# A change to a kernel

A Trainium2 kernel in Tile. Each change is traced through the code before it is run; then its result is given, and at the end why.

## The inputs

From the reference program:

~~~python
D_MODEL = 1024
BATCH = 1
SEQ = 1024
DEPTH = 1
SSM_D_INNER = D_MODEL
SSM_HEAD_DIM = 64
SSM_HEADS = SSM_D_INNER // SSM_HEAD_DIM
SSM_GROUPS = 4
SSM_D_STATE = 128
SSM_CONV = 4
SSM_CHUNK = 128
SSM_CONV_DIM = SSM_D_INNER + 2 * SSM_GROUPS * SSM_D_STATE
SB_HEAD_DIM = 128
SB_HEADS = 4
SB_QBLK = 128
NSA_HEAD_DIM = 64
NSA_Q_HEADS = 8
NSA_KV_HEADS = 2
CMP_STRIDE = 16
CMP_LEN = 2 * CMP_STRIDE
SEL_BLOCK = 64
N_SEL = 8
WINDOW = 512
NSA_QBLK = 32
D_FF = 11 * D_MODEL // 4
FFN_CONV = 3
NORM_EPS = 1e-6
NEG = -1e30
BIG = 1e30
IN_SPLIT_SIZES = (SSM_D_INNER, SSM_CONV_DIM, SSM_HEADS, 3 * SB_HEADS * SB_HEAD_DIM,
                  NSA_Q_HEADS * NSA_HEAD_DIM, 6 * NSA_KV_HEADS * NSA_HEAD_DIM, 3 * NSA_Q_HEADS, 3 * D_MODEL)
D_IN = sum(IN_SPLIT_SIZES)
kernel_name = "hybrid_ssd_stickbreak_nsa_block"
~~~

The reference program's inputs, by name, type and shape:

~~~text
x: float32 [1, 1024, 1024]
pre_mix_norm: float32 [1, 1024]
w_in: float32 [1, 1024, 9000]
ssm_conv_w: float32 [1, 4, 2048]
ssm_conv_b: float32 [1, 2048]
ssm_dt_bias: float32 [1, 16]
ssm_a_log: float32 [1, 16]
ssm_d: float32 [1, 16]
ssm_norm: float32 [1, 1024]
cmp_pos_k: float32 [1, 32, 64]
cmp_w1_k: float32 [1, 2048, 64]
cmp_w2_k: float32 [1, 64, 64]
cmp_pos_v: float32 [1, 32, 64]
cmp_w1_v: float32 [1, 2048, 64]
cmp_w2_v: float32 [1, 64, 64]
w_br_ssm: float32 [1, 1024, 1024]
w_br_sb: float32 [1, 512, 1024]
w_br_nsa: float32 [1, 512, 1024]
w_out: float32 [1, 1024, 1024]
post_mix_norm: float32 [1, 1024]
pre_ffn_norm: float32 [1, 1024]
ffn_w_up: float32 [1, 1024, 5632]
ffn_conv_w: float32 [1, 3, 5632]
ffn_conv_b: float32 [1, 5632]
ffn_w_down: float32 [1, 2816, 1024]
post_ffn_norm: float32 [1, 1024]
~~~

## The kernel

This version passes the check below. Parts that the changes do not touch are left out, as marked.

~~~python
import itertools
from contextlib import ExitStack
import numpy as np
import concourse.bass as bass
import concourse.tile as tile
from concourse import mybir
from concourse._compat import with_exitstack
F32 = mybir.dt.float32
R32 = mybir.dt.float32r
BF = mybir.dt.bfloat16
AF = mybir.ActivationFunctionType
OP = mybir.AluOpType
AX = mybir.AxisListType.X
PSUM = bass.MemoryType.PSUM
DRAM = bass.MemoryType.DRAM
T = 1024
DM = 1024
EPS = 1e-6
NEG = -1e30
# ... lines 20 to 22 left out
PV_PRE, PV_FFN, PV_SSM, PV_D, PV_CW, PV_CB, PV_FW, PV_FB, PV_PM, PV_PF = np.cumsum(
    [0, 8, 8, 8, 8, 64, 16, 132, 44, 8]).tolist()
PV_N = PV_PF + 8
C_ID, C_TI, C_MD, C_ME, C_TS, C_NT, C_NO = [128 * i for i in range(7)]
# ... lines 27 to 42 left out
    aug = np.zeros((2, 64, T), f)
# ... lines 44 to 64 left out
    add = np.where(valid, np.where(forced, f(1e30), f(0)), f(NEG)).astype(f)
# ... lines 66 to 69 left out
def layout(a):
# ... lines 71 to 92 left out
    wfm = units(w, np.concatenate(cols))
# ... lines 94 to 110 left out
    up = g["ffn_w_up"]
    dn = g["ffn_w_down"]
    dns = [units(dn[c * 128:(c + n) * 128], ar(DM)) for c, n in DOWN]
    out.update(
        xT=np.ascontiguousarray(x.T), wfm=wfm, pv=np.ascontiguousarray(pv),
# ... lines 116 to 118 left out
        w1=np.ascontiguousarray(np.stack([g["cmp_w1_k"], g["cmp_w1_v"]]).reshape(2, 32, 64, 64)
                                .transpose(0, 2, 1, 3)),
        w2=np.ascontiguousarray(np.stack([g["cmp_w2_k"], g["cmp_w2_v"]])),
        wb_ssm=units(g["w_br_ssm"], ar(DM)), wb_sb=units(g["w_br_sb"], ar(DM)),
        wb_nsa=units(g["w_br_nsa"], ar(DM)), wo=units(g["w_out"], ar(DM)),
# ... lines 124 to 141 stand in the diff
    dram = ctx.enter_context(tc.tile_pool(name="scratch", reuse_waits="tile", bufs=1, space=DRAM))
    wp = ctx.enter_context(tc.tile_pool(name="w", reuse_waits="tile", bufs=1))
    TABLE = "natural_log_exp_and_others"
    nc.scalar.preload_act_table_set(TABLE)
    tab = cp.tile([128, C_N], F32, name="tab")
    pv = cp.tile([128, PV_N], F32, name="pv")
    ones = cp.tile([128, 128], F32, name="ones")
    V.memset(ones, 1.0)
    ident = tab[:, C_ID:C_ID + 128]
    tri_i = tab[:, C_TI:C_TI + 128]
    rtab = cp.tile([128, 384], R32, name="rtab")
    tri_s_r, neg_tri_r, neg_one_r = [rtab[:, 128 * i:128 * (i + 1)] for i in range(3)]
    def rsqrt_mean(r, v, ps, n):
        V.tensor_scalar(v, ps, 1.0 / n, EPS, op0=OP.mult, op1=OP.add)
        act(r, v, AF.Ln)
        act(r, r, AF.Exp, scale=-0.5)
        V.tensor_tensor(v, v, r, op=OP.mult)
        V.tensor_tensor(v, v, r, op=OP.mult)
        V.tensor_scalar(v, v, -0.5, 1.5, op0=OP.mult, op1=OP.add)
        V.tensor_tensor(r, r, v, op=OP.mult)
    def sigmoid(dst, src):
        act(dst, src, AF.Exp, scale=-1.0)
        act(dst, dst, AF.Ln, bias=1.0)
        act(dst, dst, AF.Exp, scale=-1.0)
    def pvc(base, i, n=1):
        return pv[:, base + i:base + i + n]
    scr = {}
    def scratch(name, shape):
        scr[name] = dram.tile(shape, F32, name=name, tag=name)
        return scr[name]
    y_d = scratch("y_d", [16 * 128, T])
    g_d = scratch("g_d", [24 * 128, T])
# ... lines 174 to 187 stand in the diff
        out = []
        for h in halves:
            ps = pool.tile([128, 512], F32, name="dense", tag="dense")
            for k in range(nk):
                s = slice(k * 128, (k + 1) * 128)
                for a, b in ((hi, 0), (hi, 1), (lo, 0)):
# ... lines 194 to 199 stand in the diff
        n = len(taps) - 1
        act(o[:, hs(h)], ps, AF.Identity, bias=bias, scale=taps[0])
        if h == 0:
            V.tensor_copy(halo[:, :n], ps[:, 512 - n:])
        for d in range(1, n + 1):
            V.scalar_tensor_tensor(o[:, h * 512 + d:(h + 1) * 512], ps[:, :512 - d], taps[d],
                                   o[:, h * 512 + d:(h + 1) * 512], op0=OP.mult, op1=OP.add)
            if h == 1:
                V.scalar_tensor_tensor(o[:, 512:512 + d], halo[:, n - d:n], taps[d], o[:, 512:512 + d],
                                       op0=OP.mult, op1=OP.add)
# ... lines 210 to 213 left out
    psd = st1.enter_context(tc.tile_pool(name="psd", reuse_waits="tile", bufs=2, space=PSUM))
    psa = st1.enter_context(tc.tile_pool(name="psa", reuse_waits="tile", bufs=1, space=PSUM))
    def h_rhs(k, h):
        s = slice(h * 512, (h + 1) * 512)
        return h_hi[:, k, s], h_lo[:, k, s]
    PS_BUFS = dict(s=2, t=2, o=1, b=1)
    def ps_(tag, dt=F32):
        return psa.tile([128, 512], dt, name="ps_" + tag, tag=tag, bufs=PS_BUFS[tag])
    def ps_s():
        return ps_("s")
    def ps_t():
# ... lines 225 to 232 stand in the diff
    tmw = start.enter_context(tc.tile_pool(name="tm_w", side="right", reuse_waits="tile", bufs=1))
    n1 = ExitStack()
    n1p = n1.enter_context(tc.tile_pool(name="n1", side="right", reuse_waits="tile", bufs=1))
    def load_x(h):
        xs = []
        for k in range(8):
            x = n1p.tile([128, 512], F32, name=f"x{k}", bufs=2)
            nc.sync.dma_start(x, A["xT"][k * 128:(k + 1) * 128, hs(h)])
            xs.append(x)
        return xs
    def norm(h, xs):
        ps = psd.tile([128, 512], F32, name="dense", tag="dense")
        for k in range(8):
            sq = n1p.tile([128, 512], F32, name="sq", bufs=2)
# ... lines 247 to 255 left out
    def load_tm(ci):
        ws = []
        n = 2 * (TM_CHUNKS[ci][1] - TM_CHUNKS[ci][0])
        for p in range(4):
            raw = tmw.tile([128, 592], F32, name="traw", bufs=2)[:, :n]
            nc.sync.dma_start(raw, A[f"wtm{ci}"][p])
            hi = tmw.tile([128, 592], R32, name="thi", bufs=4)[:, :n]
            lo = tmw.tile([128, 592], R32, name="tlo", bufs=4)[:, :n]
# ... lines 264 to 272 left out
    nc.sync.dma_start(tab, A["c_tab"])
    norm(1, xs[1])
    n1.close()
    V.tensor_copy(rtab, tab[:, C_TS:C_TS + 384])
    U_CMP, U_SB, U_SSM, U_GATE = 0, 2, 14, 38
    def unit_steps(u, evict):
        w = load_w(A["wfm"][u], 1024)
        for h in range(2):
# ... lines 281 to 286 stand in the diff
        def take(self, n):
            for _ in itertools.islice(self.g, n):
                pass
        def rest(self):
# ... lines 291 to 307 stand in the diff
    nsa_stage(nc, tc, nsa, locals(), start)
    nsa.close()
    sb = ExitStack()
    sb_stage(nc, tc, sb, locals())
    sb.close()
# ... lines 313 to 322 left out
def nsa_stage(nc, tc, es, env, start):
    E = L(env)
    A, act, V, P, mm, tr, fl = E.A, E.act, E.V, E.P, E.mm, E.tr, E.fl
    ident, ps_s, ps_t, ps_o, ps_b, ps_tb = E.ident, E.ps_s, E.ps_t, E.ps_o, E.ps_b, E.ps_tb
    kp = es.enter_context(tc.tile_pool(name="nsa_k", reuse_waits="tile", bufs=1))
    qtm = kp.tile([128, 8, 512], F32, name="qtm")
    V1 = kp.tile([128, 8, 2, 2, 65], F32, name="V1")
    sg = kp.tile([128, 8, 24], F32, name="sg")
    KC = [kp.tile([128, 128], F32, name=f"KC{g}") for g in range(2)]
    VC = [kp.tile([128, 128], F32, name=f"VC{g}") for g in range(2)]
# ... lines 333 to 346 left out
    wk = early.enter_context(tc.tile_pool(name="nsa_w", side="right", reuse_waits="tile", bufs=1))
# ... lines 348 to 388 left out
        def evict(h, ps):
            for b in range(2):
                V.tensor_tensor(kk[b][:, :, h * 32:(h + 1) * 32], ps.rearrange("p (c l) -> p l c", l=16),
                                pos[:, s, b * 16:(b + 1) * 16, None].to_broadcast([128, 16, 32]), op=OP.add)
        for _ in E.unit_steps(E.U_CMP + s, evict):
# ... lines 394 to 401 left out
        pt = ps_b()
# ... lines 403 to 424 left out
    kg = es.enter_context(tc.tile_pool(name="nsa_kg", reuse_waits="tile", bufs=1))
    K1s = [[kg.tile([128, T], R32, name=f"K1_{g}_{a}") for a in range(2)] for g in range(2)]
    K2s = [[kg.tile([128, T], R32, name=f"K2_{g}_{a}") for a in range(2)] for g in range(2)]
# ... lines 428 to 432 left out
    def keys(g):
        K1, K2 = K1s[g], K2s[g]
# ... lines 435 to 453 left out
    nc.sync.dma_start(hv, bass.AP(tensor=A["hv"].tensor, offset=A["hv"].offset, ap=[[0, 128], [16, 2], [1, 16]]))
    dz = wk.tile([128, 8, 16], F32, name="dz")
    V.tensor_tensor(dz, dtr[:, :, 0:16], hv[:, 0:1, :].to_broadcast([128, 8, 16]), op=OP.add)
    da = wk.tile([128, 8, 16], F32, name="da")
    act(da, dz, AF.Abs)
    act(da, da, AF.Exp, scale=-1.0)
    act(da, da, AF.Ln, bias=1.0)
# ... lines 461 to 473 stand in the diff
    start.close()
    wk = es.enter_context(tc.tile_pool(name="nsa_q", reuse_waits="tile", bufs=2))
    def compressed(g, i):
        qs = qtm[:, i, g * 256:(g + 1) * 256]
        pq = ps_b()
        for a in range(2):
# ... lines 480 to 485 stand in the diff
        bias = wk.tile([128, 256], F32, name="cbias")
        nc.sync.dma_start(bias, A["c_bias"][g * 8 + i])
        p = wk.tile([128, 4, 64], F32, name="cp")
        pf = p.rearrange("p h n -> p (h n)")
        V.tensor_tensor(pf, ps, bias, op=OP.add)
        m4 = wk.tile([128, 8], F32, name="m4")
        V.tensor_reduce(m4[:, :4], p, axis=AX, op=OP.max)
        V.tensor_tensor(p, p, m4[:, :4, None].to_broadcast([128, 4, 64]), op=OP.subtract)
        act(pf, pf, AF.Exp)
        V.tensor_reduce(m4[:, 4:8], p, axis=AX, op=OP.add)
# ... lines 496 to 499 left out
        aug = wk.tile([128, 4, 32], BF, name="aug", bufs=3)
        P.memset(aug, 0.0)
        P.tensor_copy(aug[:, :, 0:3], qa[:, i, g * 4:(g + 1) * 4, :])
        if i >= 4:
            imp = wk.tile([128, 64], F32, name="imp")
            V.tensor_reduce(imp, p.rearrange("p h n -> p n h"), axis=AX, op=OP.add)
            im = wk.tile([128, 16], F32, name="im")
            iv = imp.rearrange("p (b r) -> p b r", r=4)
            V.tensor_reduce(im, iv, axis=AX, op=OP.add)
            V.tensor_tensor(im[:, 0:15], im[:, 0:15], iv[:, 1:16, 0], op=OP.add)
            V.tensor_tensor(im, im, fa[:, i, 0, :], op=OP.mult)
            V.tensor_tensor(im, im, fa[:, i, 1, :], op=OP.add)
            top = wk.tile([128, 8], F32, name="top")
            V.max(top, im)
            left = wk.tile([128, 16], F32, name="left")
# ... lines 515 to 536 stand in the diff
            tr(p1[:, h * 128:(h + 1) * 128], qd[:, h].rearrange("p a d -> p (a d)"), ident)
# ... lines 538 to 553 stand in the diff
                parts = [(lo, hi)] if hi - lo <= 512 else [(lo, lo + (hi - lo) // 256 * 128),
                                                          (lo + (hi - lo) // 256 * 128, hi)]
                for n, (c0, c1) in enumerate(parts):
                    pm = ps_t()
                    w = c1 - c0
                    edge = a == 1 and i >= 4 and c0 == lo
                    last = c1 == hi
                    mm(pm[:, :w], Q1[0:96, h * 128:(h + 1) * 128], K1[a][0:96, c0:c1], start=True,
                       stop=not (edge or last))
                    if edge:
                        mm(pm[:, 0:128], ident_b, mask_e, start=False, stop=not last)
# ... lines 565 to 570 stand in the diff
        MM = wk.tile([128, 4, 32], BF, name="MM")
        P.memset(MM, 0.0)
# ... lines 573 to 594 stand in the diff
                                channel_multiplier=-1)
            elif a == 1 and kb == i - 4:
# ... lines 597 to 660 stand in the diff
    A, act, V, P, mm, tr, fl = E.A, E.act, E.V, E.P, E.mm, E.tr, E.fl
    ident, ps_s, ps_t, ps_o, ps_b = E.ident, E.ps_s, E.ps_t, E.ps_o, E.ps_b
    hd = es.enter_context(tc.tile_pool(name="sb_h", reuse_waits="tile", bufs=2))
    wk = es.enter_context(tc.tile_pool(name="sb_w", reuse_waits="tile", bufs=2))
    def project(h, res):
        q_hi = hd.tile([128, T], R32, name="q_hi")
        q_lo = hd.tile([128, T], R32, name="q_lo")
        k_hi = hd.tile([128, T], R32, name="k_hi")
        k_lo = hd.tile([128, T], R32, name="k_lo")
        v = hd.tile([128, 8, 128], F32, name="v")
        res.extend((q_hi, q_lo, k_hi, k_lo, v))
# ... lines 672 to 679 left out
        def ev_v(c, ps):
            vT = hd.tile([128, 512], F32, name="vT")
            act(vT, ps, AF.Copy)
            pt = E.psd.tile([128, 512], F32, name="dense", tag="dense")
# ... lines 684 to 689 left out
    def chain(h, c, ps_z, ps_out, q_hi, q_lo, k_hi, k_lo, v):
        def tl(nm, dt=F32, bufs=None):
            return wk.tile([128, 512], dt, name=nm, tag=f"{nm}{c}", bufs=bufs)
        po = ps_out()
# ... lines 694 to 696 left out
        for kb in range(top, -1, -1):
            j = kb - 4 * c
            c0 = min(max(j, 0) * 128, 256)
            qs = slice(c * 512 + c0, (c + 1) * 512)
            ks = slice(kb * 128, (kb + 1) * 128)
            dg = slice(c0, (j + 1) * 128)
            def strict(x):
                if j >= 0:
                    P.affine_select(x[:, dg], x[:, dg], pattern=[[1, (j + 1) * 128 - c0]], compare_op=OP.is_ge,
                                    fill=0.0, base=c0 - 128 * j - 1, channel_multiplier=-1)
            pz = ps_z()
# ... lines 708 to 723 left out
            if kb > 0:
                if kb == top:
                    P.memset(R[:, :c0], 0.0)
                    P.tensor_copy(R[:, c0:], a[:, c0:])
                else:
                    P.tensor_tensor(R[:, c0:], R[:, c0:], a[:, c0:], op=OP.add)
                Rs = (tl("r_hi", R32), tl("r_lo", R32))
                act(Rs[0], R, AF.Copy)
                V.tensor_tensor(Rs[1], R, fl(Rs[0]), op=OP.subtract)
            yield
            act(a[:, c0:], pz[:, c0:], AF.Exp)
# ... lines 735 to 741 stand in the diff
        gens = [chain(h, 1, ps_s, ps_o, *qkv), chain(h, 0, ps_t, ps_b, *qkv)]
        n = m = 0
        while gens:
            for x in list(gens):
                if len(gens) == 2 and x is gens[1] and n % 2:
                    continue
                if next(x, 0) == 0:
                    gens.remove(x)
                m += 1
                if m % SB_FILL == 0:
                    fill.take(1)
            n += 1
    st = [[] for _ in range(4)]
    E.Fill(project(0, st[0])).rest()
    g0, g1 = N_GATES
    cut = [g0 + (g1 - g0) * n // 4 for n in range(5)]
    for h in range(4):
        more = [project(h + 1, st[h + 1])] if h < 3 else []
        fill = E.Fill(*more, E.gates(cut[h], cut[h + 1]))
        attend(h, fill, *st[h])
        fill.rest()
def ssd_stage(nc, tc, es, env):
    E = L(env)
    A, act, V, P, mm, tr, fl = E.A, E.act, E.V, E.P, E.mm, E.tr, E.fl
    ident, ps_s, ps_t, ps_o, ps_b, pvc = E.ident, E.ps_s, E.ps_t, E.ps_o, E.ps_b, E.pvc
# ... lines 767 to 772 stand in the diff
    def project(q, res):
        for u in range(6):
            o = gi.tile([128, T], F32, name=f"ssm{u}")
            res.append(o)
            if u < 4:
                cu = q * 4 + u
                halo = wk.tile([128, 4], F32, name="halo")
            def evict(h, ps):
                x = o[:, E.hs(h)]
                if u < 4:
                    E.conv(o, h, ps, [pvc(PV_CW, 4 * cu + 3 - d) for d in range(4)], pvc(PV_CB, cu), halo)
                tmp = wk.tile([128, 512], F32, name="ssm_t")
                silu(x, x if u < 4 else ps, tmp)
            yield from E.unit_steps(E.U_SSM + 6 * q + u, evict)
    def scan(q, fill, x0, x1, B, C, z0, z1):
# ... lines 788 to 790 left out
        hs = slice(4 * q, 4 * q + 4)
        tb = tri_i[:, None, :].to_broadcast([128, 4, 128])
        def front(c):
# ... lines 794 to 801 left out
            pt = ps_t()
# ... lines 803 to 809 left out
            cb = wk.tile([128, 128], F32, name="cb")
            V.tensor_tensor(cb, pt[:, 384:512], tri_i, op=OP.mult)
            W = wk.tile([128, 4, 128], F32, name="W")
# ... lines 813 to 820 left out
        def back(c, cs, xdt, W, Bt, xe):
# ... lines 822 to 827 left out
            if c < 7:
# ... lines 829 to 832 left out
                else:
                    V.tensor_tensor(state, state, E.eend[:, c, hs, None].to_broadcast([128, 4, 64]), op=OP.mult)
                    V.tensor_tensor(sf, sf, pst, op=OP.add)
            po = ps_o()
            for h in range(4):
                o = po[(h % 2) * 64:(h % 2 + 1) * 64, (h // 2) * 128:(h // 2 + 1) * 128]
                mm(o, xdt[:, h, :], W[:, h, :], start=h < 2, stop=c == 0, skip_group_check=True)
            if c > 0:
# ... lines 841 to 847 stand in the diff
        st = front(0)
# ... lines 849 to 855 stand in the diff
            act(zs[n], xs[n], AF.Square)
        P.tensor_tensor(z0, z0, z1, op=OP.add)
        for h in range(2):
            s = slice(h * 512, (h + 1) * 512)
            ps = ps_s()
            mm(ps, E.ones, z0[:, s], start=True, stop=True)
            E.rsqrt_mean(z1[:, s], z0[:, s], ps, 256)
        for n in range(2):
            V.scalar_tensor_tensor(xs[n], xs[n], pvc(PV_SSM, 2 * q + n), z1, op0=OP.mult, op1=OP.mult)
            r0 = (2 * q + n) * 128
            nc.sync.dma_start(E.y_d[r0:r0 + 128, :], xs[n])
# ... lines 867 to 878 stand in the diff
    load_w, fm_unit = E.load_w, E.fm_unit
# ... lines 880 to 887 stand in the diff
    hs = E.hs
    br = ExitStack()
    yp = br.enter_context(tc.tile_pool(name="y", reuse_waits="tile", bufs=9))
    bt = br.enter_context(tc.tile_pool(name="br", reuse_waits="tile", bufs=2))
    def load_y(k):
        raw = bt.tile([128, T], F32, name="yraw")
        nc.sync.dma_start(raw, E.y_d[k * 128:(k + 1) * 128, :])
        hi = yp.tile([128, T], R32, name="yhi")
        lo = yp.tile([128, T], R32, name="ylo")
        act(hi, raw, AF.Copy)
        V.tensor_tensor(lo, raw, fl(hi), op=OP.subtract)
        return hi, lo
    part = {}
    for n, (br_i, k0, nk, src) in enumerate(((2, 12, 4, "wb_nsa"), (1, 8, 4, "wb_sb"), (0, 0, 8, "wb_ssm"))):
        ys = [load_y(k0 + k) for k in range(nk)]
        for j in range(8):
            pss = fm_unit(psd, load_w(A[src][j], nk * 128), lambda k, h: [y[:, hs(h)] for y in ys[k]], nk)
            e = bt.tile([128, T], F32, name="ge")
            nc.sync.dma_start(e, E.g_d[(br_i * 8 + j) * 128:(br_i * 8 + j + 1) * 128, :])
            for h in range(2):
# ... lines 908 to 914 left out
                elif n == 2:
                    P.tensor_tensor(b, part[h, j], b, op=OP.add)
                    hi, lo = mix[h, j] = hi_t(), lo_t()
                    act(hi, b, AF.Copy)
                    V.tensor_tensor(lo, b, fl(hi), op=OP.subtract)
    br.close()
    op = ExitStack()
    ow = op.enter_context(tc.tile_pool(name="ow", reuse_waits="tile", bufs=2))
    for h in range(2):
        o = ow.tile([128, 8, 512], F32, name="o")
        ss = ow.tile([128, 512], F32, name="oss")
        def sumsq(j, src):
            if j == 0:
                act(ss, src, AF.Square)
# ... lines 929 to 935 stand in the diff
            r = ow.tile([128, 512], F32, name="orstd")
            E.rsqrt_mean(r, ss, ps, DM)
            return r
        for j in range(8):
            ps, = fm_unit(psd, load_w(A["wo"][j], 1024), lambda k, _: mix[h, k], 8, halves=(h,))
            act(o[:, j, :], ps, AF.Copy)
# ... lines 942 to 1000 stand in the diff
            for k in range(nf):
                for n, (a, b) in enumerate(((hi, 0), (hi, 1), (lo, 0))):
                    mm(ps[:, :W], a[:, k * 128:(k + 1) * 128], ms[k][b][:, s], start=k == 0 and n == 0,
# ... lines 1004 to 1024 stand in the diff
    arrays = layout(inputs)
    arrays.update(consts())
    nc = bacc.Bacc("TRN2", target_bir_lowering=False, num_devices=1)
# ... lines 1028 to 1034 stand in the diff
~~~

## The check

Each version is built for the chip and then run in the instruction-level simulator with its race detector on. The run must end, and the outputs must be finite and agree with the reference within bounds. A version can fail by a data race, a semaphore race, a deadlock, NaN or inf, wrong values, a read of memory that it has not written, or a refusal by the build. The simulator fills memory that was never written with NaN and refuses most reads of bytes that still belong to an earlier tile. Tile gives a tile its slot at its first write; tiles of one tag take their slots in the order in which the code first writes them, while other ready work may be reordered; a deadlock over slots is found when the kernel is built. The race detector takes semaphore waits and drains, with what follows from them, as order. Queue order serves between TensorE's matmuls and transposes, except in the row-tile case below; on another engine it does not order a compute instruction's write after an earlier compute instruction's read, whatever the distance. It also counts as data races, when nothing orders them, two engines on one PSUM bank and 32-partition quadrant, reads included; two matmuls from different row tiles of one tiling mode into one bank and quadrant; and two Pool instructions in which different Q7 cores both read or both write the same 16 partitions, the cores being counted from each operand's start partition. A wait on an engine's compute instruction covers its earlier compute instructions. Most reads of SBUF or PSUM bytes last written under another tensor's name are refused, padding included.

## Change 1, to the kernel above

~~~diff
--- before.py
+++ after.py
@@ -124,18 +124,28 @@
         wup=units(up, fch), **{f"wdn{i}": d for i, d in enumerate(dns)})
     return out
 TM_CHUNKS = [(0, 256), (256, 512), (512, 768), (768, 1064)]
-DOWN = [(0, 4), (4, 4), (8, 4), (12, 4), (16, 4), (20, 2)]
-N_GATES = (12, 17)
-NSA_FILL = (2, 2, 2, 2, 2, 1, 1, 0)
+DOWN = [(0, 4), (4, 4), (8, 4), (12, 4), (16, 2), (18, 4)]
+LAST = [(0, 512), (512, 768), (768, 1024)]
+N_GATES = (9, 14)
+NSA_FILL = (2, 0)
+NSA_SLOTS = 9
+NSA_LAG = 2
 SB_FILL = 3
 SSD_FILL = 2
+SSD_LAST = 4
+SSD_GATES = 4
 @with_exitstack
 def trunk(ctx: ExitStack, tc: tile.TileContext, A: dict, outT: bass.AP, dbg=None):
     nc = tc.nc
     act = nc.scalar.activation
     V, P = nc.vector, nc.gpsimd
-    mm = nc.tensor.matmul
-    tr = nc.tensor.transpose
+    in_order = [False]
+    def pe(f):
+        def g(*a, **k):
+            i = f(*a, **k)
+            return tc.keep_in_program_order(i) if in_order[0] else i
+        return g
+    mm, tr = pe(nc.tensor.matmul), pe(nc.tensor.transpose)
     def fl(ap):
         return ap.bitcast(F32)
     cp = ctx.enter_context(tc.tile_pool(name="const", reuse_waits="tile", bufs=1))
@@ -174,14 +184,12 @@
     x1_d = scratch("x1_d", [DM, T])
     if dbg is not None:
         dbg.update(scr)
-    def load_w(src, n, bufs=2, pool=None, raws=2):
-        pool = pool or wp
-        raw = pool.tile([128, n], F32, name="wraw", bufs=raws)
+    def load_w(src, n, tiles=None):
+        raw = wp.tile([128, n], F32, name="wraw", bufs=2)
         nc.sync.dma_start(raw, src)
-        hi = pool.tile([128, n], R32, name="whi", bufs=bufs)
-        lo = pool.tile([128, n], R32, name="wlo", bufs=bufs)
+        hi, lo = tiles or (wp.tile([128, n], R32, name="whi", bufs=2), wp.tile([128, n], R32, name="wlo", bufs=2))
         act(hi, raw, AF.Copy)
-        P.tensor_tensor(lo, raw, fl(hi), op=OP.subtract)
+        (V if tiles else P).tensor_tensor(lo, raw, fl(hi), op=OP.subtract)
         return hi, lo
     def fm_unit(pool, w, rhs, nk, halves=(0, 1)):
         hi, lo = w
@@ -194,6 +202,15 @@
                     mm(ps, a[:, s], rhs(k, h)[b], start=k == 0 and a is hi and b == 0, stop=k == nk - 1 and a is lo)
             out.append(ps)
         return out
+    def half_unit(pool, w, rhs, nk, h, out):
+        ps = pool.tile([128, 512], F32, name="dense", tag="dense")
+        out.append(ps)
+        hi, lo = w
+        for k in range(nk):
+            s = slice(k * 128, (k + 1) * 128)
+            for a, b in ((hi, 0), (hi, 1), (lo, 0)):
+                mm(ps, a[:, s], rhs(k, h)[b], start=k == 0 and a is hi and b == 0, stop=k == nk - 1 and a is lo)
+            yield
     def hs(h):
         return slice(h * 512, (h + 1) * 512)
     def conv(o, h, ps, taps, bias, halo):
@@ -225,8 +242,8 @@
         return ps_("t")
     def ps_o():
         return ps_("o")
-    def ps_b():
-        return ps_("b")
+    def ps_b(dt=F32):
+        return ps_("b", dt)
     def ps_tb():
         return ps_("t", BF)
     start = ExitStack()
@@ -281,6 +298,12 @@
             ps, = fm_unit(psd, w, h_rhs, 8, halves=(h,))
             evict(h, ps)
             yield
+    def fine_steps(u, evict):
+        w = load_w(A["wfm"][u], 1024)
+        for h in range(2):
+            out = []
+            yield from half_unit(psd, w, h_rhs, 8, h, out)
+            evict(h, out[0])
     class Fill:
         def __init__(self, *gens):
             self.g = itertools.chain(*gens)
@@ -291,17 +314,18 @@
             for _ in self.g:
                 pass
     gp = st1.enter_context(tc.tile_pool(name="gp", reuse_waits="tile", bufs=2))
-    def gates(j0, j1):
+    def gates(j0, j1, steps=unit_steps):
         for j in range(j0, j1):
             def evict(h, ps):
                 e = gp.tile([128, 512], F32, name="gate_e")
                 sigmoid(e, ps)
                 nc.sync.dma_start(g_d[j * 128:(j + 1) * 128, hs(h)], e)
-            yield from unit_steps(U_GATE + j, evict)
+            yield from steps(U_GATE + j, evict)
     keep = st1.enter_context(tc.tile_pool(name="keep", reuse_waits="tile", bufs=1))
     dt_t = keep.tile([128, 8, 16], F32, name="dt_t")
     dta_hi = keep.tile([128, 8, 16], R32, name="dta_hi")
     dta_lo = keep.tile([128, 8, 16], R32, name="dta_lo")
+    dta = keep.tile([128, 8, 16], F32, name="dta")
     eac = keep.tile([128, 8, 16], F32, name="eac")
     eend = keep.tile([128, 8, 16], F32, name="eend")
     nsa = ExitStack()
@@ -461,13 +485,8 @@
     V.scalar_tensor_tensor(E.dt_t, dz, 0.0, da, op0=OP.max, op1=OP.add)
     ea = wk.tile([128, 16], F32, name="ea")
     act(ea, hv[:, 1, :], AF.Exp)
-    dta = wk.tile([128, 8, 16], F32, name="dta")
+    dta = E.dta
     V.scalar_tensor_tensor(dta, E.dt_t, -1.0, ea[:, None, :].to_broadcast([128, 8, 16]), op0=OP.mult, op1=OP.mult)
-    df = dta.rearrange("p c h -> p (c h)")
-    for lhs, dst in ((E.tri_i, E.eac), (E.ones, E.eend)):
-        ps = ps_b()
-        mm(ps[:, :128], lhs, df, start=True, stop=True)
-        act(dst.rearrange("p c h -> p (c h)"), ps[:, :128], AF.Exp)
     V.tensor_copy(E.dta_hi, dta)
     V.tensor_tensor(E.dta_lo, dta, fl(E.dta_hi), op=OP.subtract)
     early.close()
@@ -480,6 +499,7 @@
             tr(pq[:, a * 128:(a + 1) * 128], qs[:, a * 128:(a + 1) * 128], ident)
         qT = wk.tile([128, 2, 128], F32, name="qT", bufs=1)
         act(qT.rearrange("p a b -> p (a b)"), pq[:, :256], AF.Copy)
+        yield
         ps = pq[:, 256:]
         for a in range(2):
             mm(ps[:, a * 128:(a + 1) * 128], qT[:, a, :], KC[g], start=True, stop=True)
@@ -515,22 +535,24 @@
             V.match_replace(left, in_to_replace=top, in_values=im, imm_value=-3e38)
             V.tensor_tensor(left, left, im, op=OP.is_equal)
             V.tensor_scalar(aug[:, :, 3:19], left[:, None, :].to_broadcast([128, 4, 16]), NEG, None, op0=OP.mult)
+        for _ in range(3):
+            yield
         pt = ps_b()
         for a in range(2):
             tr(pt[:, a * 128:(a + 1) * 128], pf[:, a * 128:(a + 1) * 128], ident)
         pT = wk.tile([128, 2, 128], F32, name="pT", bufs=1)
         act(pT.rearrange("p a b -> p (a b)"), pt[:, :256], AF.Copy)
+        yield
         po = pt[:, 256:]
         for a in range(2):
             mm(po[:, a * 128:(a + 1) * 128], pT[:, a, :], VC[g], start=True, stop=True)
         y = wk.tile([128, 4, 64], F32, name="yacc", bufs=4)
         V.tensor_tensor(y, po.rearrange("p (h d) -> p h d", h=4),
                         sg[:, i, g * 4:(g + 1) * 4, None].to_broadcast([128, 4, 64]), op=OP.mult)
-        return g, i, qs, aug, y
-    def operands(g, i, qs, aug, y):
+        yield
         Q1 = wk.tile([128, 512], R32, name="Q1", bufs=3)
         Q2 = wk.tile([128, 512], R32, name="Q2", bufs=3)
-        p1 = ps_t()
+        p1 = ps_b()
         qd = wk.tile([128, 4, 2, 64], F32, name="qd", tag="qd", bufs=1)
         V.tensor_copy(qd, qs.rearrange("p (h d) -> p h d", h=4)[:, :, None, :].to_broadcast([128, 4, 2, 64]))
         for h in range(4):
@@ -538,16 +560,20 @@
         act(Q2, p1, AF.Copy)
         act(Q1[0:64, :], p1[0:64], AF.Copy)
         V.tensor_tensor(Q2[64:128, :], p1[64:128], fl(Q2[64:128, :]), op=OP.subtract)
-        p2 = ps_tb()
+        yield
+        yield
+        p2 = ps_b(BF)
         for h in range(4):
             tr(p2[64:96, h * 128:(h + 1) * 128], aug[:, h, :], ident_b)
         V.tensor_copy(Q1[64:96, :], p2[64:96])
-        return g, i, Q1, Q2, y
-    def maxima(g, i, Q1, Q2, y):
+        res[g, i] = Q1, Q2, y
+    def maxima(g, i):
         K1 = K1s[g]
+        Q1 = res[g, i][0]
         k0s = (0, max(0, i - 4))
         mx = wk.tile([128, 4, 2, 2], F32, name="mx")
         P.memset(mx, -3e38)
+        count = 0
         for h in range(4):
             for a in range(2):
                 lo, hi = k0s[a] * 128, (i + 1) * 128
@@ -565,6 +591,9 @@
                     if last:
                         mm(pm[:, w - 128:w], ident_b, mask_d, start=False, stop=True)
                     V.tensor_reduce(mx[:, h, a, n:n + 1], pm[:, :w], axis=AX, op=OP.max)
+                    count += 1
+                    if count % 2 == 0:
+                        yield
         m = wk.tile([128, 4, 2], F32, name="m")
         V.tensor_reduce(m, mx, axis=AX, op=OP.max)
         V.tensor_scalar(m, m, -1.0, None, op0=OP.mult)
@@ -573,22 +602,20 @@
         mv = MM[:, :, 0:4].rearrange("p h (a s) -> p h a s", a=2)
         V.tensor_copy(mv[:, :, :, 0], m)
         V.tensor_tensor(mv[:, :, :, 1], m, mv[:, :, :, 0], op=OP.subtract)
+        yield
         p3 = ps_tb()
         for h in range(4):
             tr(p3[96:128, h * 128:(h + 1) * 128], MM[:, h, :], ident_b)
         V.tensor_copy(Q1[96:128, :], p3[96:128])
-        return g, i, Q1, Q2, y
-    anchor = [None]
-    def attend(g, i, Q1, Q2, y):
-        K1, K2 = K1s[g], K2s[g]
-        k0s = (0, max(0, i - 4))
-        todo = []
-        def score(a, kb):
+    def attend():
+        run = []
+        def score(g, i, a, kb):
+            Q1, Q2, _ = res[g, i]
             pz = ps_s()
             ks = slice(kb * 128, (kb + 1) * 128)
-            anchor[0] = mm(pz, K1[a][:, ks], Q1, start=True, stop=False)
-            mm(pz, K2[a][:, ks], Q2, start=False, stop=True)
-            w = wk.tile([128, 4, 128], F32, name="wT", bufs=3)
+            mm(pz, K1s[g][a][:, ks], Q1, start=True, stop=False)
+            mm(pz, K2s[g][a][:, ks], Q2, start=False, stop=True)
+            w = wk.tile([128, 4, 128], F32, name="wT", bufs=4)
             act(w.rearrange("p h q -> p (h q)"), pz, AF.Exp)
             if kb == i:
                 P.affine_select(w, w, pattern=[[0, 4], [1, 128]], compare_op=OP.is_ge, fill=0.0, base=0,
@@ -597,64 +624,80 @@
                 P.affine_select(w, w, pattern=[[0, 4], [-1, 128]], compare_op=OP.is_ge, fill=0.0, base=-1,
                                 channel_multiplier=1)
             return w
-        def value(a, kb, w):
-            if kb == k0s[a]:
-                po[a] = ps_o()
-            mm(po[a][:65], V1[:, kb, a, g, :], w.rearrange("p h q -> p (h q)"), start=(kb == k0s[a]),
-               stop=(kb == i))
+        def value(w, g, i, a, kb):
+            k0 = max(0, i - 4) if a else 0
+            if kb == k0:
+                po[0] = ps_o()
+            mm(po[0][:65], V1[:, kb, a, g, :], w.rearrange("p h q -> p (h q)"), start=(kb == k0), stop=(kb == i))
             if kb == i:
-                oT[a] = wk.tile([128, 512], F32, name="oT", bufs=2)
-                act(oT[a][:65], po[a][:65], AF.Copy)
-        def merge(a):
+                oT = wk.tile([128, 512], F32, name="oT", bufs=2)
+                act(oT[:65], po[0][:65], AF.Copy)
+                later.append((1, lambda: merge(oT, g, i, a)))
+        def merge(oT, g, i, a):
+            y = res[g, i][2]
             pb = ps_s()
             pbv = pb[:, :4 * 66].rearrange("p (h d) -> p h d", h=4)
             for h in range(4):
-                tr(pbv[:, h, 0:65], oT[a][:65, h * 128:(h + 1) * 128], ident[:65, :65])
+                tr(pbv[:, h, 0:65], oT[:65, h * 128:(h + 1) * 128], ident[:65, :65])
             f = wk.tile([128, 4], F32, name="of")
             V.reciprocal(f, pbv[:, :, 64])
             V.tensor_tensor(f, f, sg[:, i, (a + 1) * 8 + g * 4:(a + 1) * 8 + (g + 1) * 4], op=OP.mult)
             o = wk.tile([128, 4, 64], F32, name="ob")
             V.tensor_tensor(o, pbv[:, :, 0:64], f[:, :, None].to_broadcast([128, 4, 64]), op=OP.mult)
             V.tensor_tensor(y, y, o, op=OP.add)
-        po, oT = {}, {}
-        blocks = [(a, kb) for a in range(2) for kb in range(k0s[a], i + 1)]
-        n0 = i + 1
-        ws = []
-        for n, (a, kb) in enumerate(blocks):
-            ws.append(score(a, kb))
-            if n >= 1:
-                value(*blocks[n - 1], ws[n - 1])
-            if n == n0 + min(1, i):
-                merge(0)
-        value(*blocks[-1], ws[-1])
-        return g, i, y, lambda: merge(1)
-    def finish(g, i, y, merge):
-        merge()
-        pt = ps_s()
-        yf = y.rearrange("p h d -> p (h d)")
-        for a in range(2):
-            tr(pt[:, a * 128:(a + 1) * 128], yf[:, a * 128:(a + 1) * 128], ident)
-        yT = wk.tile([128, 2, 128], F32, name="yT", bufs=1)
-        act(yT.rearrange("p a b -> p (a b)"), pt[:, :256], AF.Copy)
-        r0 = (12 + 2 * g) * 128
-        nc.sync.dma_start(E.y_d[r0:r0 + 256, i * 128:(i + 1) * 128].rearrange("(a p) q -> p a q", p=128), yT)
+            if a == 1:
+                later.append((2, lambda: finish(g, i, y)))
+        def finish(g, i, y):
+            pt = ps_s()
+            yf = y.rearrange("p h d -> p (h d)")
+            for a in range(2):
+                tr(pt[:, a * 128:(a + 1) * 128], yf[:, a * 128:(a + 1) * 128], ident)
+            yT = wk.tile([128, 2, 128], F32, name="yT", bufs=1)
+            act(yT.rearrange("p a b -> p (a b)"), pt[:, :256], AF.Copy)
+            r0 = (12 + 2 * g) * 128
+            nc.sync.dma_start(E.y_d[r0:r0 + 256, i * 128:(i + 1) * 128].rearrange("(a p) q -> p a q", p=128), yT)
+        po, later, wait = [None], [], []
+        while True:
+            b = yield
+            now = [f for n, f in later if n == 0]
+            later[:] = [(n - 1, f) for n, f in later if n > 0]
+            wait.append(b and (score(*b), *b))
+            for f in now:
+                f()
+            b = yield
+            if len(wait) > NSA_LAG:
+                b = wait.pop(0)
+                if b:
+                    value(*b)
     order = [(g, i) for g in range(2) for i in range(8)]
-    fill = E.Fill(E.gates(0, N_GATES[0]))
-    ca, cb, cm = [], [], []
-    for n in range(-3, 16):
-        if n + 3 < 16:
-            ca.append(compressed(*order[n + 3]))
-        if 0 <= n + 2 < 16:
-            cb.append(operands(*ca.pop(0)))
-        if 0 <= n + 1 < 16:
-            cm.append(maxima(*cb.pop(0)))
-            if n == -1:
-                fill.take(4)
-        if n >= 0:
+    res = {}
+    fill = E.Fill(E.gates(0, N_GATES[0], E.fine_steps))
+    E.in_order[0] = True
+    att = attend()
+    next(att)
+    for n in range(-2, 17):
+        ga = compressed(*order[n + 2]) if 0 <= n + 2 < 16 else iter(())
+        gb = maxima(*order[n + 1]) if 0 <= n + 1 < 16 else iter(())
+        blocks = []
+        if 0 <= n < 16:
             g, i = order[n]
-            finish(*attend(*cm.pop(0)))
-            with tc.issue_after(anchor[0].ins):
-                fill.take(NSA_FILL[i])
+            blocks = [(g, i, a, kb) for a in range(2) for kb in range(max(0, i - 4) if a else 0, i + 1)]
+        slots = max(NSA_SLOTS, len(blocks)) if n < 16 else NSA_LAG + 6
+        blocks = [None] * (slots - len(blocks)) + blocks
+        for b in blocks:
+            att.send(b)
+            idle = next(ga, 0) == 0
+            idle = next(gb, 0) == 0 and idle
+            fill.take(NSA_FILL[0] if b is None else NSA_FILL[1] + idle)
+            next(att)
+        for _ in itertools.chain(ga, gb):
+            pass
+    df = E.dta.rearrange("p c h -> p (c h)")
+    for lhs, dst in ((E.tri_i, E.eac), (E.ones, E.eend)):
+        ps = ps_b()
+        mm(ps[:, :128], lhs, df, start=True, stop=True)
+        act(dst.rearrange("p c h -> p (c h)"), ps[:, :128], AF.Exp)
+    E.in_order[0] = False
     fill.rest()
 def sb_stage(nc, tc, es, env):
     E = L(env)
@@ -735,7 +778,7 @@
             strict(a)
             mm(po[:, c0:], v[:, kb, :], a[:, c0:], start=kb == top, stop=kb == 0, skip_group_check=True)
             yield
-        y = wk.tile([128, 512], F32, name="ysb", bufs=1)
+        y = wk.tile([128, 512], F32, name="ysb", bufs=2)
         act(y, po, AF.Copy)
         nc.sync.dma_start(E.y_d[(8 + h) * 128:(9 + h) * 128, c * 512:(c + 1) * 512], y)
     def attend(h, fill, *qkv):
@@ -767,6 +810,7 @@
     gi = es.enter_context(tc.tile_pool(name="ssd_g", reuse_waits="tile", bufs=2))
     wk = es.enter_context(tc.tile_pool(name="ssd_w", reuse_waits="tile", bufs=2))
     tri_i = E.tri_i
+    last = [None]
     def silu(dst, src, tmp):
         E.sigmoid(tmp, src)
         V.tensor_tensor(dst, src, tmp, op=OP.mult)
@@ -841,7 +885,7 @@
                 yf = yi.rearrange("p h d -> p (h d)")
                 for n in range(2):
                     ns = slice(n * 128, (n + 1) * 128)
-                    mm(po[:, ns], yf[:, ns], ident, start=False, stop=True, skip_group_check=True)
+                    last[0] = mm(po[:, ns], yf[:, ns], ident, start=False, stop=True, skip_group_check=True)
             for n in range(2):
                 V.scalar_tensor_tensor(xs[n][:, cs], xs[n][:, cs], pvc(PV_D, 2 * q + n), po[:, n * 128:(n + 1) * 128],
                                        op0=OP.mult, op1=OP.add)
@@ -849,7 +893,7 @@
         for c in range(8):
             new = front(c + 1) if c < 7 else None
             back(*st)
-            fill.take(SSD_FILL)
+            fill.take(SSD_FILL if q < 3 else c < SSD_LAST)
             st = new
         for n in range(2):
             V.tensor_tensor(xs[n], xs[n], zs[n], op=OP.mult)
@@ -867,12 +911,13 @@
     st = [[] for _ in range(4)]
     E.Fill(project(0, st[0])).rest()
     g1 = N_GATES[1]
-    cut = [g1 + (24 - g1) * n // 4 for n in range(5)]
+    cut = [g1 + (24 - SSD_GATES - g1) * n // 3 for n in range(4)] + [24]
     for q in range(4):
         more = [project(q + 1, st[q + 1])] if q < 3 else []
         fill = E.Fill(*more, E.gates(cut[q], cut[q + 1]))
         scan(q, fill, *st[q])
-        fill.rest()
+        with tc.issue_after(last[0].ins):
+            fill.rest()
 def tail_stage(nc, tc, es, env):
     E = L(env)
     A, act, V, P, mm, tr, fl, pvc = E.A, E.act, E.V, E.P, E.mm, E.tr, E.fl, E.pvc
@@ -880,8 +925,8 @@
     psd = es.enter_context(tc.tile_pool(name="psd2", reuse_waits="tile", bufs=6, space=PSUM))
     psn = es.enter_context(tc.tile_pool(name="psn", reuse_waits="tile", bufs=2, space=PSUM))
     mp = es.enter_context(tc.tile_pool(name="mixed", reuse_waits="tile", bufs=1))
-    def hi_t():
-        return mp.tile([128, 512], R32, name="hi", bufs=16)
+    def hi_t(dt=R32):
+        return mp.tile([128, 512], dt, name="hi", bufs=16)
     def lo_t(dt=R32):
         return mp.tile([128, 512], dt, name="lo", bufs=17)
     mix, h2 = {}, {}
@@ -929,7 +974,7 @@
             else:
                 sq = ow.tile([128, 512], F32, name="osq")
                 act(sq, src, AF.Square)
-                P.tensor_tensor(ss, ss, sq, op=OP.add)
+                V.tensor_tensor(ss, ss, sq, op=OP.add)
         def rstd():
             ps = psn.tile([128, 512], F32, name="psn", tag="psn")
             mm(ps, E.ones, ss, start=True, stop=True)
@@ -942,59 +987,103 @@
             sumsq(j, ps)
         r = rstd()
         for j in range(8):
-            x = ow.tile([128, 512], F32, name="ox")
+            x = ow.tile([128, 512], F32, name="ox", bufs=8)
             nc.sync.dma_start(x, A["xT"][j * 128:(j + 1) * 128, hs(h)])
             V.scalar_tensor_tensor(o[:, j, :], o[:, j, :], pvc(PV_PM, j), r, op0=OP.mult, op1=OP.mult)
             V.tensor_tensor(o[:, j, :], o[:, j, :], x, op=OP.add)
             sumsq(j, o[:, j, :])
             nc.sync.dma_start(E.x1_d[j * 128:(j + 1) * 128, hs(h)], o[:, j, :])
         r = rstd()
-        for j in range(8):
-            V.scalar_tensor_tensor(o[:, j, :], o[:, j, :], pvc(PV_FFN, j), r, op0=OP.mult, op1=OP.mult)
-            hi, lo = h2[h, j] = hi_t(), lo_t()
-            act(hi, o[:, j, :], AF.Copy)
-            V.tensor_tensor(lo, o[:, j, :], fl(hi), op=OP.subtract)
+        for j in range(9):
+            if j < 8:
+                i = V.scalar_tensor_tensor(o[:, j, :], o[:, j, :], pvc(PV_FFN, j), r, op0=OP.mult, op1=OP.mult)
+                tc.keep_in_program_order(i)
+                hi, lo = h2[h, j] = hi_t(), lo_t()
+                act(hi, o[:, j, :], AF.Copy)
+            if j > 0:
+                hi, lo = h2[h, j - 1]
+                if j % 2:
+                    P.tensor_tensor(lo, o[:, j - 1, :], fl(hi), op=OP.subtract)
+                else:
+                    tc.keep_in_program_order(V.tensor_tensor(lo, o[:, j - 1, :], fl(hi), op=OP.subtract))
     op.close()
     fw = es.enter_context(tc.tile_pool(name="ffn", reuse_waits="tile", bufs=1))
     acc = fw.tile([128, 8, T], F32, name="acc")
     def h2_rhs(k, h):
         return h2[h, k]
-    def up(f, s):
-        u = 2 * f + s
-        pss = fm_unit(psd, load_w(A["wup"][u], 1024), h2_rhs, 8)
-        o = fw.tile([128, T], F32, name=f"u{s}", bufs=2 - s)
-        halo = fw.tile([128, 4], F32, name="halo", bufs=2)
-        for h, ps in enumerate(pss):
-            E.conv(o, h, ps, [pvc(PV_FW, 3 * u + 2 - d) for d in range(3)], pvc(PV_FB, u), halo)
-        return o
+    def up_tiles():
+        return [(fw.tile([128, T], F32, name=f"u{s}", bufs=2), fw.tile([128, 4], F32, name="halo", bufs=4))
+                for s in range(2)]
+    def up(f, tiles, halves=(0, 1)):
+        for s, (o, halo) in enumerate(tiles):
+            u = 2 * f + s
+            w = load_w(A["wup"][u], 1024)
+            for h in halves:
+                ps, = fm_unit(psd, w, h2_rhs, 8, halves=(h,))
+                E.conv(o, h, ps, [pvc(PV_FW, 3 * u + 2 - d) for d in range(3)], pvc(PV_FB, u), halo)
+            if s == 0 and halves[-1] == 1:
+                act(o, o, AF.Gelu_apprx_tanh)
+        if halves[-1] == 0:
+            return
+        a, b = tiles[0][0], tiles[1][0]
+        V.tensor_tensor(a, a, b, op=OP.mult)
+        hi = fw.tile([128, T], R32, name="mhi", bufs=6)
+        lo = fw.tile([128, T], R32, name="mlo", bufs=6)
+        act(hi, a, AF.Copy)
+        V.tensor_tensor(lo, a, fl(hi), op=OP.subtract)
+        ms.append((hi, lo))
+    def down(ci, ms, also=None):
+        nf = DOWN[ci][1]
+        for j in range(8):
+            pss = fm_unit(psd, load_w(A[f"wdn{ci}"][j], nf * 128), lambda k, h: [m[:, hs(h)] for m in ms[k]], nf)
+            for h, ps in enumerate(pss):
+                if ci == 0:
+                    act(acc[:, j, hs(h)], ps, AF.Copy)
+                else:
+                    V.tensor_tensor(acc[:, j, hs(h)], acc[:, j, hs(h)], ps, op=OP.add)
+            if also:
+                also(j)
+    todo = None
+    last = len(DOWN) - 1
+    first = [up_tiles() for _ in range(2)]
+    for f, tiles in enumerate(first):
+        up(f, tiles, (0,))
     for ci, (f0, nf) in enumerate(DOWN):
         ms = []
         for f in range(f0, f0 + nf):
-            a = up(f, 0)
-            act(a, a, AF.Gelu_apprx_tanh)
-            b = up(f, 1)
-            V.tensor_tensor(a, a, b, op=OP.mult)
-            hi = fw.tile([128, T], R32, name="mhi", bufs=5)
-            lo = fw.tile([128, T], R32, name="mlo", bufs=5)
-            act(hi, a, AF.Copy)
-            V.tensor_tensor(lo, a, fl(hi), op=OP.subtract)
-            ms.append((hi, lo))
-        last = ci == len(DOWN) - 1
+            if f < len(first):
+                up(f, first[f], (1,))
+            else:
+                up(f, up_tiles())
+        if ci < last - 1:
+            down(ci, ms)
+        elif ci < last:
+            todo = ms
+    tc.keep_in_program_order(nc.scalar.preload_act_table_set(E.TABLE))
+    ws, x1s = [], []
+    down(last - 1, todo, lambda j: ws.append(load_w(A[f"wdn{last}"][j], 512, (hi_t(), lo_t()))))
+    for j in range(8):
+        x1s.append((hi_t(F32), lo_t(F32)))
+        for h in range(2):
+            nc.sync.dma_start(x1s[j][h], E.x1_d[j * 128:(j + 1) * 128, hs(h)])
+    nf = DOWN[last][1]
+    ended = None
+    def start_norm(s, ss):
+        W = s.stop - s.start
+        ps = psn.tile([128, 512], F32, name="psn", tag="psn")
+        mm(ps[:, :W], E.ones, ss[:, :W], start=True, stop=True)
+        r = fw.tile([128, T], F32, name="u1", bufs=2)
+        E.rsqrt_mean(r[:, :W], ss[:, :W], ps[:, :W], DM)
         for j in range(8):
-            if not last:
-                pss = fm_unit(psd, load_w(A[f"wdn{ci}"][j], nf * 128), lambda k, h: [m[:, hs(h)] for m in ms[k]], nf)
-                for h, ps in enumerate(pss):
-                    if ci == 0:
-                        act(acc[:, j, hs(h)], ps, AF.Copy)
-                    else:
-                        V.tensor_tensor(acc[:, j, hs(h)], acc[:, j, hs(h)], ps, op=OP.add)
-    tc.keep_in_program_order(nc.scalar.preload_act_table_set(E.TABLE))
-    NP = 4
-    W = T // NP
-    ws = [load_w(A[f"wdn{ci}"][j], nf * 128, bufs=8, pool=fw) for j in range(8)]
-    for q in range(NP):
-        s = slice(q * W, (q + 1) * W)
-        ss = fw.tile([128, W], F32, name="fss", bufs=2)
+            V.tensor_tensor(acc[:, j, s], acc[:, j, s], r[:, :W], op=OP.mult)
+            h = s.start // 512
+            x1 = x1s[j][h][:, s.start - h * 512:s.stop - h * 512]
+            (V if s.stop == T and j % 2 else P).tensor_tensor(x1, x1, acc[:, j, s], op=OP.add)
+            nc.sync.dma_start(E.outT[j * 128:(j + 1) * 128, s], x1)
+    for s0, s1 in LAST:
+        s = slice(s0, s1)
+        W = s1 - s0
+        ss = fw.tile([128, T], F32, name="u0", bufs=2)
         for j in range(8):
             ps = psd.tile([128, 512], F32, name="dense", tag="dense")
             hi, lo = ws[j]
@@ -1004,21 +1093,17 @@
                        stop=k == nf - 1 and n == 2)
             V.tensor_tensor(acc[:, j, s], acc[:, j, s], ps[:, :W], op=OP.add)
             if j == 0:
-                act(ss, acc[:, j, s], AF.Square)
+                act(ss[:, :W], acc[:, j, s], AF.Square)
             else:
-                sq = fw.tile([128, W], F32, name="fsq", bufs=2)
-                act(sq, acc[:, j, s], AF.Square)
-                P.tensor_tensor(ss, ss, sq, op=OP.add)
-        ps = psn.tile([128, 512], F32, name="psn", tag="psn")
-        mm(ps[:, :W], E.ones, ss, start=True, stop=True)
-        r = fw.tile([128, W], F32, name="frstd", bufs=2)
-        E.rsqrt_mean(r, ss, ps[:, :W], DM)
-        for j in range(8):
-            V.scalar_tensor_tensor(acc[:, j, s], acc[:, j, s], pvc(PV_PF, j), r, op0=OP.mult, op1=OP.mult)
-            x1 = fw.tile([128, W], F32, name="fx1", bufs=2)
-            nc.sync.dma_start(x1, E.x1_d[j * 128:(j + 1) * 128, s])
-            V.tensor_tensor(x1, x1, acc[:, j, s], op=OP.add)
-            nc.sync.dma_start(E.outT[j * 128:(j + 1) * 128, s], x1)
+                sq = fw.tile([128, 512], F32, name="fsq", bufs=2)
+                act(sq[:, :W], acc[:, j, s], AF.Square)
+                V.tensor_tensor(ss[:, :W], ss[:, :W], sq[:, :W], op=OP.add)
+            act(acc[:, j, s], acc[:, j, s], AF.Copy, scale=pvc(PV_PF, j))
+            if j == 3 and ended:
+                start_norm(*ended)
+                ended = None
+        ended = s, ss
+    start_norm(*ended)
 def kernel(**inputs):
     import concourse.bacc as bacc
     from concourse.bass_utils import run_bass_kernel_spmd
@@ -1028,7 +1113,7 @@
     A = {k: nc.dram_tensor("in_" + k, v.shape, mybir.dt.from_np(v.dtype), kind="ExternalInput").ap()
          for k, v in arrays.items()}
     outT = nc.dram_tensor("out_0_dram", (DM, T), F32, kind="ExternalOutput").ap()
-    with tile.TileContext(nc) as tc:
+    with tile.TileContext(nc, schedule_with_timeline_sim=True) as tc:
         trunk(tc, A, outT)
     r = run_bass_kernel_spmd(nc, [{"in_" + k: v for k, v in arrays.items()}], core_ids=[0])
     return np.ascontiguousarray(r.results[0]["out_0_dram"].T)[None]
~~~

### Trace

1. Hunks in order.
- Constants: `DOWN` ends (16,2),(18,4); `LAST`; `N_GATES` (9,14); NSA slot constants.
- `mm`/`tr` can be pinned to program order.
- `load_w` takes outside tiles, with `lo` on V.
- `half_unit` and `fine_steps` yield per k on tag `dense` (2 slots).
- `ps_b` takes a dtype.
- `dta` moves to `keep`; the `eac`/`eend` matmuls move to the end of NSA.
- `compressed` absorbs `operands`; `p1` and `p2` move from tag `t` to `b` (1 slot).
- `maxima` yields.
- `attend` becomes one coroutine with lag 2; `wT` gets 4 bufs.
- `ysb` gets 2 bufs.
- SSD: new gate cuts and `issue_after`.
- Tail: `ox` 8 bufs, `lo` written one trip late, `up` split by halves, `mhi`/`mlo` 6 bufs, `ws` and `x1s` on tags `hi`/`lo`, `ss`/`r` on `u0`/`u1`.
- A scheduler flag.

2. `dta`, `eac`, `eend`. `dta` is written before `early.close()` and lives in `keep`. The names `eac`/`eend` are read in printed code only in `ssd_stage`, after the moved block. `tri_i @ df` has the same operands as before.

3. Tag `b`, one slot. Inside one `compressed` the order is `pq`, `pt`, `p1`, `p2`. Each tile's readers are written before the next `ps_b()`: the `ps` add, the `y` multiply, the `Q2` subtract and the `Q1` copy. Only one `ga` lives at a time, since `itertools.chain(ga, gb)` drains it. It has 1+3+1+1+2 = 8 yields, so the ninth `next` ends it, matching `NSA_SLOTS = 9`. `res[g, i]` is set in trip n = index−2, before `maxima` in trip index−1. `p2` is a BF transpose output with 128-long even runs, as before.

4. `wT`, 4 slots. Each step appends one score, then pops once `len(wait) > 2`. Step t scores block t and values block t−2, so three are live at most. `po[0]` (tag `o`, one slot) is renewed at `kb == k0`; the previous group's `act(oT[:65], po[0][:65], …)` was traced one value earlier. For i=0 the blocks (a=0,kb=0) and (a=1,kb=0) each open and close a group.

5. `later` timing. A value at the end of step t appends (1, merge). Step t+1 lowers it to 0 and step t+2 runs it. `merge(a=1)` appends (2, finish) after the rebuild, so finish runs at t+5. The last block is scored at step L and valued at L+2, merged at L+4, finished at L+7. Trip 16 has `NSA_LAG + 6` = 8 steps, L+1 to L+8, so the last finish is traced. `oT` has 2 slots; values ending groups at t and t+1 merge at t+2 and t+3, and the next group end is several steps later.

6. Can `Q1`/`Q2` (3 slots) or `yacc` (4) form a cycle with PE in program order? In trip n, `Q1` of tile n+2 takes the slot of tile n−1, whose last score was in trip n−1. That slot is free. `yacc` of n+2 takes the slot of n−2, finished by step 7 of trip n−1, and every trip before trip 16 has at least 9 steps. `ps_s` users (`pz`, `pb`, `pt`) are each read right after writing, and those readers depend only on earlier PE work. `fill` holds one `dense` tile across yields, evicted before the tile two later. No cycle is visible in NSA.

7. Gate ranges. NSA covers 0–9 and SB 9–14. SSD `cut` = 14 + 6n//3 = 14, 16, 18, 20, then 24, so all 24 gates are written. `c < SSD_LAST` passes a bool to `islice`, which is an integer 0 or 1. `last[0]` is set for c > 0 before `issue_after`. The closure `evict` in `gates` runs while its `j` is current.

8. Tags `hi` (16) and `lo` (17) through the output projection. `mix` takes 16 `hi`. `h2[0,j]` needs slots of `mix[0,*]`, which are free after half 0's `wo` matmuls. The same holds for half 1. The delayed loop writes `lo` for j−1 at j = 1..8, so all eight are written, in order. `o` row j−1 is already scaled by then. P operands are SBUF from partition 0.

9. Split `up`. `first` allocates `u0`×2, `u1`×2 (bufs 2) and `halo`×4 (bufs 4), all filled by `up(f, tiles, (0,))`. `conv` at h=0 writes `o[:, 0:512]` and `halo[:, :2]`. The h=1 pass reads that halo. Gelu runs on full `o` only when `halves[-1] == 1`, after both halves. `up(0, first[0], (1,))` needs no new `u` slot, so f=2 waits only on f=0's `hi`/`lo` split. `ms` is looked up in the enclosing scope at call time and names the current list.

10. `mhi`, 6 slots. Chunks 0–3 use 4 each and are consumed at once. Chunk 4 (2 tiles, `todo`) and chunk 5 (4 tiles) are live together: 6, exactly the count. The total 4·4+2+4 = 22 matches 2816/128. `wdn5` has 4·128 = 512 columns, matching `load_w(…, 512, …)`; `layout` builds it from `DOWN`.

11. `ws` and `x1s`. All 16 `h2` pairs are released after the last `up` matmuls, which precede `down(last - 1, …)`. `ws` takes 8 `hi` and 8 `lo`; `x1s` takes 8 more of each. That is 16 of 16 and 16 of 17 live together, with no seventeenth `hi`. `x1s[j][0]` is an F32 tile filled by an F32 DMA on sync, so no cast occurs. `x1_d` was written in both halves earlier. `wraw` alternates `wdn4` and `wdn5` loads; the latter's consumers need only `hi`/`lo` slots, which the earlier ups release.

12. Final loop. W = 512, 256, 256. `ss` #1 and #2 take the two `u0` slots. #1 is released by `start_norm` at j=3 of trip 2, before #3 is written at j=0 of trip 3. `rsqrt_mean` uses `ss[:, :W]` as scratch after the matmul has read it. Squares are taken before `act(acc, acc, Copy, scale=PV_PF)`, so the result is acc·g·r as before. For s = 768:1024, h=1 and the `x1` slice is 256:512. For 512:768 it is 0:256. The line `hi, lo = ws[j]` and `ms` (chunk 5) match nf=4. A pointer scale on ScalarE is listed in the Trainium skill's "ScalarE: Activation LUTs"; whether this builder takes it with `Copy` the Trainium skill does not say.

13. Space in the tail, KiB per partition.
- Before: `acc` 32, `u0` 8, `u1` 4, `mhi`/`mlo` 40, ffn weights with 256 columns 2+8+8 = 18, small tiles about 8, total about 110.
- After: 32+8+8+48, plus `fsq` 4, total about 100.
- The ffn phase shrinks.
- `ow`: `ox` grows from 4 to 16, giving 32+4+4+4+16 = 60 beside `mixed` 66 and `wp` 24, far under 208.
- NSA grows by `wT` 2 KiB and `dta` 0.5 KiB; SB by 2.5 KiB. The totals cannot be formed because those pools are partly left out.

14. Weighing. No printed line gives a certain fault. The exact-fit slot counts close: `hi` 16/16, `mhi` 6/6, halo 4/4, and the last finish at L+7 within L+8. The riskiest new access is the reuse of the single `b` bank under forced PE order, closed by each tile's readers being traced before the next `ps_b()` and by `for _ in itertools.chain(ga, gb)`. Remaining risks are NSA or SB space and a slot cycle from the ordering pins. The forecast is a pass.

Verdict before the run: it passes the check (chance of passing: 70 in 100).

### Result

The version passed the check.

## Why change 1 passed

A near version produced NaN or inf:

~~~text
NonfiniteError: y_d_69 has 16384 nan elements, 12.5%
~~~

From that version to this one:

~~~diff
--- before.py
+++ after.py
@@ -127,5 +127,5 @@
 DOWN = [(0, 4), (4, 4), (8, 4), (12, 4), (16, 2), (18, 4)]
 LAST = [(0, 512), (512, 768), (768, 1024)]
-N_GATES = (10, 16)
+N_GATES = (9, 14)
 NSA_FILL = (2, 0)
 NSA_SLOTS = 9
@@ -133,4 +133,6 @@
 SB_FILL = 3
 SSD_FILL = 2
+SSD_LAST = 4
+SSD_GATES = 4
 @with_exitstack
 def trunk(ctx: ExitStack, tc: tile.TileContext, A: dict, outT: bass.AP, dbg=None):
@@ -681,5 +683,5 @@
             g, i = order[n]
             blocks = [(g, i, a, kb) for a in range(2) for kb in range(max(0, i - 4) if a else 0, i + 1)]
-        slots = max(NSA_SLOTS, len(blocks)) if n < 16 else 6
+        slots = max(NSA_SLOTS, len(blocks)) if n < 16 else NSA_LAG + 6
         blocks = [None] * (slots - len(blocks)) + blocks
         for b in blocks:
@@ -809,4 +811,5 @@
     wk = es.enter_context(tc.tile_pool(name="ssd_w", reuse_waits="tile", bufs=2))
     tri_i = E.tri_i
+    last = [None]
     def silu(dst, src, tmp):
         E.sigmoid(tmp, src)
@@ -883,5 +886,5 @@
                 for n in range(2):
                     ns = slice(n * 128, (n + 1) * 128)
-                    mm(po[:, ns], yf[:, ns], ident, start=False, stop=True, skip_group_check=True)
+                    last[0] = mm(po[:, ns], yf[:, ns], ident, start=False, stop=True, skip_group_check=True)
             for n in range(2):
                 V.scalar_tensor_tensor(xs[n][:, cs], xs[n][:, cs], pvc(PV_D, 2 * q + n), po[:, n * 128:(n + 1) * 128],
@@ -891,5 +894,5 @@
             new = front(c + 1) if c < 7 else None
             back(*st)
-            fill.take(SSD_FILL)
+            fill.take(SSD_FILL if q < 3 else c < SSD_LAST)
             st = new
         for n in range(2):
@@ -909,10 +912,11 @@
     E.Fill(project(0, st[0])).rest()
     g1 = N_GATES[1]
-    cut = [g1 + (24 - g1) * n // 4 for n in range(5)]
+    cut = [g1 + (24 - SSD_GATES - g1) * n // 3 for n in range(4)] + [24]
     for q in range(4):
         more = [project(q + 1, st[q + 1])] if q < 3 else []
         fill = E.Fill(*more, E.gates(cut[q], cut[q + 1]))
         scan(q, fill, *st[q])
-        fill.rest()
+        with tc.issue_after(last[0].ins):
+            fill.rest()
 def tail_stage(nc, tc, es, env):
     E = L(env)
@@ -1110,5 +1114,5 @@
          for k, v in arrays.items()}
     outT = nc.dram_tensor("out_0_dram", (DM, T), F32, kind="ExternalOutput").ap()
-    with tile.TileContext(nc) as tc:
+    with tile.TileContext(nc, schedule_with_timeline_sim=True) as tc:
         trunk(tc, A, outT)
     r = run_bass_kernel_spmd(nc, [{"in_" + k: v for k, v in arrays.items()}], core_ids=[0])
~~~

The place that separates the two versions is the drain of the `attend` coroutine. `finish` alone stores the NSA rows of `y_d`, and it is traced only if the driver sends enough steps. With the last block scored at step L, `len(wait) > NSA_LAG` values it at L+2, the merge queued by `later.append((1, …merge…))` runs at L+4, and the finish queued by `later.append((2, …finish…))` runs at L+7. The drain needs 7 steps; `else NSA_LAG + 6` gives 8.

The near version had `else 6` and stopped at L+6, so `finish(1, 7, y)` was never traced. Its store covers rows 1792 to 2047 and columns 896 to 1023. `load_y` reads 128 × 1024 = 131072 elements per tile; a missing 128 × 128 block is 16384, or 12.5%, as the message says. The read is likely `load_y(14)`; the message does not name it.

The deciding rule comes from the code: deferred work exists only if the loop reaches it. The NaN is the simulator's fill for unwritten memory. The earlier kernel was protected by `finish(*attend(*cm.pop(0)))`, called directly for every tile. On a chip the near version would likely read old DRAM contents (not run).

The trace in hindsight. Step 5 decided it: value at L+2, merge at L+4, finish at L+7, inside 8 drain steps; the recount agrees, and the near version's 6 steps fall one short. The result settles three doubts for the build and the simulator: `Copy` with `scale=pvc(PV_PF, j)` is accepted (step 12), the NSA and SB pools fit (step 13), and the ordering pins form no slot cycle (step 14). Step 2 rested on left-out lines for other reads of `eac` and `eend`. Step 8 did not count the `part` tiles, whose allocation is left out.

To carry over. When direct calls become a lagged coroutine with a countdown list, count the steps from the last input to the last store and compare them with the drain steps that the driver sends.
